# A change to a kernel

A Trainium2 kernel in Tile for eight cores. Each change is traced through the code before it is run; then its result is given, and at the end why.

## The inputs

From the reference program:

~~~python
D_MODEL = 2048
BATCH = 1
SEQ = 512
DEPTH = 1
HEAD_DIM = 128
ATTN_HEADS = 8
ATTN_KV_HEADS = 2
ATTN_WIDTH = ATTN_HEADS * HEAD_DIM
KV_WIDTH = ATTN_KV_HEADS * HEAD_DIM
DN_HEADS = 8
DN_KEY_DIM = 128
DN_VAL_DIM = 128
DN_KEY_WIDTH = DN_HEADS * DN_KEY_DIM
DN_VAL_WIDTH = DN_HEADS * DN_VAL_DIM
MIX_WIDTH = ATTN_WIDTH + DN_VAL_WIDTH
N_DIR = 2
DN_QKV_WIDTH = 2 * DN_KEY_WIDTH + DN_VAL_WIDTH
IN_WIDTH = ATTN_WIDTH + 2 * KV_WIDTH + DN_QKV_WIDTH + DN_VAL_WIDTH + 2 * N_DIR * DN_HEADS
SHORT_CONV = 3
FFN_CONV = 3
D_FF = 5632
GRID_W = 64
ROPE_THETA = 10000.0
Q_BLOCK = 128
DN_CHUNK = 64
NORM_EPS = 1e-6
N_MOD = 6
kernel_name = "hymba_axial_gqa_gated_deltanet_convffn_adaln"
_drawn_inputs = setup_float32
def setup_float32(seed: int = 0) -> dict:
    key = jax.random.key(0)
    ks = jax.random.split(key, 17)
    f32 = jnp.float32
    nrm = lambda k_, shape, s: jax.random.normal(k_, shape, f32) * s
    x = jax.random.normal(ks[0], (BATCH, SEQ, D_MODEL), f32)
    c = jax.random.normal(ks[1], (BATCH, D_MODEL), f32)
    w_ada = nrm(ks[2], (DEPTH, D_MODEL, N_MOD * D_MODEL), D_MODEL ** -0.5)
    b_ada = nrm(ks[3], (DEPTH, N_MOD * D_MODEL), 0.02)
    w_in = nrm(ks[4], (DEPTH, D_MODEL, IN_WIDTH), D_MODEL ** -0.5)
    attn_q_norm = 1.0 + nrm(ks[5], (DEPTH, HEAD_DIM), 0.02)
    attn_k_norm = 1.0 + nrm(ks[6], (DEPTH, HEAD_DIM), 0.02)
    dn_conv_w = nrm(ks[7], (DEPTH, SHORT_CONV, DN_QKV_WIDTH), SHORT_CONV ** -0.5)
    dn_A_log = jnp.log(jax.random.uniform(ks[8], (DEPTH, N_DIR, DN_HEADS), f32, 1.0, 16.0))
    dt = jnp.exp(jax.random.uniform(ks[9], (DEPTH, N_DIR, DN_HEADS), f32,
                                    float(np.log(1e-3)), float(np.log(1e-1))))
    dn_dt_bias = dt + jnp.log(-jnp.expm1(-dt))
    dn_norm_w = 1.0 + nrm(ks[10], (DEPTH, DN_VAL_DIM), 0.02)
    w_out = nrm(ks[11], (DEPTH, MIX_WIDTH, D_MODEL), MIX_WIDTH ** -0.5)
    w_up = nrm(ks[12], (DEPTH, D_MODEL, 2 * D_FF), D_MODEL ** -0.5)
    w_ffn_conv = nrm(ks[13], (DEPTH, FFN_CONV, 2 * D_FF), FFN_CONV ** -0.5)
    b_ffn_conv = nrm(ks[14], (DEPTH, 2 * D_FF), 0.02)
    w_down = nrm(ks[15], (DEPTH, D_FF, D_MODEL), D_FF ** -0.5)
    final_norm = 1.0 + nrm(ks[16], (D_MODEL,), 0.02)
    return {"x": x, "c": c, "w_ada": w_ada, "b_ada": b_ada, "w_in": w_in,
            "attn_q_norm": attn_q_norm, "attn_k_norm": attn_k_norm, "dn_conv_w": dn_conv_w,
            "dn_A_log": dn_A_log, "dn_dt_bias": dn_dt_bias, "dn_norm_w": dn_norm_w,
            "w_out": w_out, "w_up": w_up, "w_ffn_conv": w_ffn_conv, "b_ffn_conv": b_ffn_conv,
            "w_down": w_down, "final_norm": final_norm}
def setup_float32(seed=0):
    import zlib
    import numpy as np
    out = dict(_drawn_inputs(seed))
    spreads = {}
    factors = {'attn_q_norm': 8.0,
     'attn_k_norm': 8.0,
     'dn_norm_w': 7.012,
     'b_ffn_conv': 4.912,
     'final_norm': 2.906}
    for name, (base, spread) in spreads.items():
        noise = np.random.default_rng([zlib.crc32(name.encode()), seed]).standard_normal(out[name].shape)
        drawn = base * np.exp(spread * noise) if base else spread * noise
        out[name] = __import__('jax').numpy.asarray(drawn.astype(out[name].dtype))
    for name, factor in factors.items():
        out[name] = (out[name] * factor).astype(out[name].dtype)
    return out
def setup_inputs():
    return {k: jnp.asarray(v).astype(jnp.bfloat16) for k, v in setup_float32(0).items()}
~~~

## The kernel

This version passes the check below.

~~~python
import math
import ml_dtypes
import numpy as np
import concourse.bass as bass
from concourse import mybir
AF = mybir.ActivationFunctionType
ALU = mybir.AluOpType
BF = mybir.dt.bfloat16
F32 = mybir.dt.float32
MUL, ADD, SUB, MAX, MIN = ALU.mult, ALU.add, ALU.subtract, ALU.max, ALU.min
P = 128
S = 512
D = 2048
KT = 16
EPS = 1e-6
HD = 128
FW = 704
AW = 1024
KVW = 256
HOFF = KT * 2 * 704 * 2
KB = 1024
UPSEG = ((0, 704, 0), (640, 704, 704), (0, 640, 768))
def upcol(i):
    return i * P if i < 5 else (768 + (i - 5) * P if i < 10 else 640)
def input_shard_spec():
    return {"w_down": (None, ("core_a", "core_b", "hbm"), None)}
def _consts():
    i = np.arange(P)
    k, j = i[:, None], i[None, :]
    blk = 16
    kb, jb = k // blk, j // blk
    c = {}
    c["ident"] = (k == j)
    c["ones"] = np.ones((P, P))
    c["cmF"] = (k > j)
    c["cmB"] = (k < j)
    c["triF"] = (k <= j)
    c["triB"] = (k >= j)
    c["negF"] = np.where(k > j, -30000.0, 0.0)
    c["negB"] = np.where(k < j, -30000.0, 0.0)
    c["bdF"] = (kb == jb) & (k < j)
    c["bdB"] = (kb == jb) & (k > j)
    c["obF"] = kb < jb
    c["obB"] = kb > jb
    rot = np.zeros((P, P))
    for base in (0, 64):
        for a in range(32):
            rot[base + 32 + a, base + a] = -1.0
            rot[base + a, base + 32 + a] = 1.0
    c["rot"] = rot
    c["bsum"] = (k % 16) == (j % 16)
    names = list(c)
    arr = np.concatenate([np.asarray(c[n], np.float32) for n in names], axis=1)
    pos = np.arange(S)
    inv = 10000.0 ** (-np.arange(0, 64, 2, dtype=np.float32) / 64.0)
    ar = (pos // 64).astype(np.float32)[:, None] * inv
    ac = (pos % 64).astype(np.float32)[:, None] * inv
    cosT = np.concatenate([np.cos(ar), np.cos(ar), np.cos(ac), np.cos(ac)], 1).T
    sinT = np.concatenate([np.sin(ar), np.sin(ar), np.sin(ac), np.sin(ac)], 1).T
    sel = np.zeros((P, 2, 32), np.float32)
    for s_ in range(8):
        for q in range(16):
            for e in range(2):
                sel[s_ * 16 + q, e, e * 16 + q] = 1.0
    arr = np.concatenate([arr, sel.reshape(P, 64), cosT, sinT], axis=1)
    return names, arr.astype(ml_dtypes.bfloat16)
M2K = {"P1": "w1", "Q1": "w2", "OT": "w4", "G1": "w5", "N": "w0", "NT": "w1", "H1": "w2", "NT2": "w3", "N2": "w5",
       "HH": "x0", "zv": "x1", "nw": "x2", "qdec": "x3", "Aq": "x4", "kdec": "x5",
       "Q2": "x6", "P2": "x7", "Q4": "x8", "P4": "x9", "G2": "x10", "Q8": "x11", "G4": "x12", "G8": "x13",
       "EB1": "x8", "EQ1": "x9", "EOT": "x10", "H2": "x6", "NT4": "x7",
       "ET": "x14", "zk": "x15", "keg": "x16", "ktv": "x17"}
M2K = {k: (v[0], int(v[1:])) for k, v in M2K.items()}
WOFF = {"dk": 84, "dq": 88, "dv": 92, "av": 96, "ak": 100, "aq": 104, "dz": 108, "gt": 112}
SILU, LNEXP = "silu_and_others", "natural_log_exp_and_others"
def kernel(tc, ins, outs):
    nc = tc.nc
    ctx_pools = []
    def pool(name, bufs=1, psum=False):
        g = tc.psum_pool(name=name, bufs=bufs) if psum else tc.sbuf_pool(name=name, bufs=bufs)
        p = g.__enter__()
        ctx_pools.append(g)
        return p
    pid = nc.sync.partition_id()
    vpid = nc.vector.partition_id()
    cst = pool("cst")
    M = pool("M")
    wk = pool("wk")
    psA = pool("psA", 3, True)
    psB = pool("psB", 3, True)
    psH = pool("psH", 1, True)
    psO = pool("psO", 1, True)
    dn = pool("dn")
    PS = {"mm": psA, "t": psB, "h": psH, "o": psO}
    def mt_(name, shape, off, dt=BF):
        return M.tile(shape, dt, name=name, offset=int(off * KB))
    def mm(out, lhsT, rhs, start=True, stop=True):
        return nc.tensor.matmul(out, lhsT, rhs, start=start, stop=stop)
    NOSYNC = mybir.DependencyInfo(mybir.DependencyClass.NoSync, mybir.DependencyReason.DATA)
    table = {"cur": None, "pre": None, "since": []}
    def use_table(need):
        if table["cur"] == need:
            return
        p = nc.scalar.preload_act_table_set(need)
        for i in table["since"]:
            tc.add_manual_dep(p.ins, i.ins.name, NOSYNC, reason="act table order")
        if table["pre"] is not None:
            tc.add_manual_dep(p.ins, table["pre"].ins.name, NOSYNC, reason="act table order")
        table.update(cur=need, pre=p, since=[])
    def act(out, in_, f, **kw):
        need = {AF.Silu: SILU, AF.Exp: LNEXP, AF.Ln: LNEXP}.get(f)
        if need:
            use_table(need)
        i = nc.scalar.activation(out, in_, f, **kw)
        if need:
            tc.add_manual_dep(i.ins, table["pre"].ins.name, NOSYNC, reason="act table order")
            table["since"].append(i)
        return i
    def after(i, *prev):
        for p in prev:
            tc.add_manual_dep(i.ins, p.ins.name, NOSYNC, reason="queue order")
        return i
    def warm(n, rhs, tag, *prev):
        ps = bankf(tag)
        for _ in range(n):
            i = after(mm(ps[:], ident, rhs), *prev)
        return i
    lastld = [None]
    def load(out, in_):
        i = nc.sync.dma_start(out=out, in_=in_)
        if lastld[0] is not None:
            tc.add_manual_dep(i.ins, lastld[0].ins.name, NOSYNC, reason="load order")
        lastld[0] = i
        return i
    def bankf(tag="mm"):
        return PS[tag].tile([P, S], F32, name=tag, tag=tag)
    def bankh(tag="t"):
        return PS[tag].tile([P, 1024], BF, name=tag, tag=tag)
    V = nc.vector
    G = nc.gpsimd
    flip = [0]
    def evac(out, in_):
        flip[0] ^= 1
        if flip[0]:
            V.tensor_copy(out, in_)
        else:
            act(out, in_, AF.Copy)
    use_table(SILU)
    names, arr = _consts()
    NCONST = arr.shape[1]
    cdram = nc.inline_tensor(arr, name="kconsts")
    ctile = cst.tile([P, len(names) * P + 64], BF, name="ctile")
    C = {n: ctile[:, i * P:(i + 1) * P] for i, n in enumerate(names)}
    o0 = len(names) * P
    sel = ctile[:, o0:o0 + 64].rearrange("p (j m) -> p j m", j=2)
    o1 = o0 + 64
    rope = mt_("rope", [P, 2 * S], 74)
    cosT, sinT = rope[:, 0:S], rope[:, S:2 * S]
    identt = cst.tile([P, P], BF, name="identt")
    ident = identt[:]
    bs16 = C["bsum"][:, 0:16]
    GRP = [list(range(8))]
    modr = cst.tile([32, P], F32, name="modr")
    mod2r = cst.tile([64, P], F32, name="mod2r")
    kvall = mt_("kvall", [P, 8, 2 * P], 76)
    x_in = ins["x"]
    crow = cst.tile([KT, P], BF, name="crow")
    load(crow[:], ins["c"][0].rearrange("(k p) -> k p", p=P))
    nc.scalar.dma_start(out=identt[:], in_=cdram[:, 0:P])
    badaR = cst.tile([6, 256], BF, name="badaR")
    xt = mt_("xt", [P, 4, D], 121)
    for t in range(3):
        load(xt[:, t, :], x_in[0, t * P:(t + 1) * P, :])
        if t == 0:
            load(badaR[:], ins["b_ada"][0].rearrange("(j r c) -> j r c", j=6, r=8)[:, bass.ds(pid, 1), :].squeeze(1))
    wada_v = ins["w_ada"][0].rearrange("(k p) (j r c) -> p k j r c", p=P, j=6, r=8)
    ada_t = {}
    def load_ada(j, off):
        ada_t[j] = mt_(f"ada{j}", [P, KT, 256], off)
        load(ada_t[j][:], wada_v[:, :, j, bass.ds(pid, 1), :].squeeze(2))
    load_ada(1, 137)
    load_ada(0, 145)
    load(xt[:, 3, :], x_in[0, 3 * P:4 * P, :])
    win = ins["w_in"][0].rearrange("(k p) c -> p k c", p=P)
    QKV0 = AW + 2 * KVW
    Z0 = QKV0 + 3072
    G0 = Z0 + 1024
    wq = {}
    def load_w(name, base, idx, n=P, after=None):
        t = mt_("w_" + name, [P, KT, n], WOFF[name])
        if after is not None:
            V.tensor_copy(t[0:1, 0, 0:1], after)
        load(t[:], win[:, :, bass.ds(idx * n + base, n)] if idx is not None else win[:, :, base:base + n])
        wq[name] = t
    load_w("gt", G0, None, 32)
    rowsT = cst.tile([P, P], BF, name="rowsT")
    V.memset(rowsT[:], 0.0)
    load(rowsT[0:9, :], ins["dn_conv_w"][0].rearrange("t (a h c) -> (t a) h c", a=3, h=8)[:, bass.ds(pid, 1), :].squeeze(1))
    load(rowsT[9:10, :], ins["attn_q_norm"][0:1, :])
    load(rowsT[10:11, :], ins["attn_k_norm"][0:1, :])
    dtb = cst.tile([P, 16], BF, name="dtb")
    load(dtb[:], ins["dn_dt_bias"].rearrange("a b c -> a (b c)").to_broadcast([P, 16]))
    alog = cst.tile([P, 16], BF, name="alog")
    load(alog[:], ins["dn_A_log"].rearrange("a b c -> a (b c)").to_broadcast([P, 16]))
    identf = cst.tile([P, P], F32, name="identf")
    V.tensor_copy(identf[:], ident)
    cc_g = tc.collective(replica_groups=GRP, shared_outs=[modr[:], kvall[:], mod2r[:]], sems=3)
    cc = cc_g.__enter__()
    def allgather(cc, dst, src, pat, sem, acq):
        inc = cc.remote_dma_broadcast_einops(dst, src, remote_sem=sem, repeat=pat)
        cc.wait_inc(sem, inc, acquire=[acq])
    def alltoall(cc, dst, src, pat, sem, acq):
        inc = cc.remote_dma_broadcast_einops(dst, src, remote_sem=sem, rearrange=pat)
        cc.wait_inc(sem, inc, acquire=[acq])
    pt = bankh()
    nc.tensor.transpose(pt[:, 0:KT], crow[:], ident[0:KT, 0:KT])
    cT = cst.tile([P, KT], BF, name="cT")
    act(cT[:], pt[:, 0:KT], AF.Silu)
    use_table(LNEXP)
    def mod_send(js, nm, recv, sem, tag):
        n = len(js) * 2
        m = cst.tile([P, n], F32, name=nm)
        ps = PS[tag].tile([P, n], F32, name=tag, tag=tag)
        for a, j in enumerate(js):
            for t in range(2):
                for k in range(KT):
                    mm(ps[:, a * 2 + t:a * 2 + t + 1], ada_t[j][:, k, t * P:(t + 1) * P], cT[:, k:k + 1], k == 0, k == KT - 1)
        for a, j in enumerate(js):
            V.tensor_tensor(m[:, a * 2:a * 2 + 2], ps[:, a * 2:a * 2 + 2], bview[:, j, :], ADD)
        ps = PS[tag].tile([n, P], F32, name=tag, tag=tag)
        last = nc.tensor.transpose(ps[:], m[:], identf[:])
        mt = cst.tile([n, P], F32, name=nm + "t")
        V.tensor_copy(mt[:], ps[:])
        allgather(cc, recv[:], mt[:], "R f p -> S (R f) p", sem, recv[:])
        return mt, last
    def mod_recv(n, recv, tag):
        ps = PS[tag].tile([P, 8, n], F32, name=tag, tag=tag)
        nc.tensor.transpose(ps[:].rearrange("p r f -> p (r f)"), recv[:], identf[0:8 * n, 0:8 * n])
        return ps
    ss = cst.tile([P, 8], F32, name="ss")
    rx = cst.tile([P, 4], F32, name="rx")
    hn1 = mt_("hn1", [P, KT, S], 0)
    HX = 1152
    def x_norm(t):
        junk = mt_("junk", [P, D], 24)
        act(junk[:, 0:HX], xt[:, t, 0:HX], AF.Square, accum_out=ss[:, 2 * t:2 * t + 1])
        junk2 = mt_("junk2", [P, D], 28)
        V.scalar_tensor_tensor(junk2[:, HX:D], xt[:, t, HX:D], 1.0, xt[:, t, HX:D], MUL, MUL, accum_out=ss[:, 2 * t + 1:2 * t + 2])
        V.tensor_tensor(rx[:, t:t + 1], ss[:, 2 * t:2 * t + 1], ss[:, 2 * t + 1:2 * t + 2], ADD)
        act(rx[:, t:t + 1], rx[:, t:t + 1], AF.Ln, scale=1.0 / D, bias=epsc(nc, cst, EPS))
        act(rx[:, t:t + 1], rx[:, t:t + 1], AF.Exp, scale=-0.5)
        V.tensor_scalar(xt[:, t, :], xt[:, t, :], rx[:, t:t + 1], None, MUL)
        for k2 in range(2):
            pt = bankh("mm")
            for u in range(8):
                k = k2 * 8 + u
                i = nc.tensor.transpose(pt[:, u * P:(u + 1) * P], xt[:, t, k * P:(k + 1) * P], ident)
                if t == 3:
                    after(i, wlast)
            evac(hn1[:, k2 * 8:k2 * 8 + 8, t * P:(t + 1) * P], pt[:].rearrange("p (u c) -> p u c", u=8))
    for t in range(3):
        x_norm(t)
    pt = bankh()
    nc.tensor.transpose(pt[:, 0:6], badaR[:, 0:128], ident[0:6, 0:6])
    nc.tensor.transpose(pt[:, 6:12], badaR[:, 128:256], ident[0:6, 0:6])
    badaT = cst.tile([P, 12], F32, name="badaT")
    V.tensor_copy(badaT[:], pt[:, 0:12])
    bview = badaT[:].rearrange("p (t j) -> p j t", t=2)
    mod1t, mlast = mod_send([1, 0], "mod1", modr, cc.sems[0], "h")
    wlast = warm(6, xt[:, 0, 0:S], "o", mlast)
    x_norm(3)
    hold = mod1t[0:1, 0:1]
    load_w("dk", QKV0 + 1024, pid, after=hold)
    load(ctile[:], cdram[:, 0:o1])
    load_w("dq", QKV0, pid)
    load_w("dv", QKV0 + 2048, pid)
    kvh = pid // 4
    load_w("ak", AW, kvh)
    load_w("av", AW + KVW, kvh)
    ropek = mt_("ropek", [P, 2 * P], 30)
    load(ropek[:, 0:P], cdram[:, bass.ds((pid % 4) * P + o1, P)])
    load(ropek[:, P:2 * P], cdram[:, bass.ds((pid % 4) * P + o1 + S, P)])
    load(rope[:], cdram[:, o1:o1 + 2 * S])
    load_w("aq", 0, pid)
    load_w("dz", Z0, pid)
    nwb = cst.tile([P, P], BF, name="nwb")
    load(nwb[:], ins["dn_norm_w"][0:1, :].to_broadcast([P, P]))
    load_ada(2, 60)
    wout = mt_("wout", [P, 2, D], 113)
    load(wout[:], ins["w_out"][0].rearrange("(u r p) c -> p u r c", u=2, r=8)[:, :, bass.ds(pid, 1), :].squeeze(2))
    xown = mt_("xown", [64, D], 80)
    xv = x_in[0].rearrange("(t r q) c -> t r q c", t=4, r=8)
    for t in range(4):
        load(xown[t * 16:(t + 1) * 16, :], xv[t, bass.ds(pid, 1), :, :].squeeze(0))
    load_ada(4, 36)
    load_ada(3, 44)
    load_ada(5, 52)
    modp = mod_recv(4, modr, "h")
    sc1 = cst.tile([P, KT], F32, name="sc1")
    sh1 = cst.tile([P, KT], F32, name="sh1")
    V.tensor_scalar(sc1[:].rearrange("p (r t) -> p r t", t=2), modp[:, :, 0:2], 1.0, None, ADD)
    V.tensor_copy(sh1[:].rearrange("p (r t) -> p r t", t=2), modp[:, :, 2:4])
    for k in range(KT):
        if k % 3 == 1:
            act(hn1[:, k, :], hn1[:, k, :], AF.Identity, scale=sc1[:, k:k + 1], bias=sh1[:, k:k + 1])
        else:
            V.tensor_scalar(hn1[:, k, :], hn1[:, k, :], sc1[:, k:k + 1], sh1[:, k:k + 1], MUL, ADD)
    pt = bankh()
    nc.tensor.transpose(pt[:, 0:P], rowsT[:], ident)
    vec = cst.tile([P, 12], F32, name="vec")
    V.tensor_copy(vec[:], pt[:, 0:12])
    pj = {}
    def proj(n):
        pj[n] = bankf()
        for k in range(KT):
            mm(pj[n][:], wq[n][:, k, :], hn1[:, k, :], k == 0, k == KT - 1)
    def proj_tok(n, tag="mm"):
        pp = bankf(tag)
        for t in range(4):
            for k in range(KT):
                mm(pp[:, t * P:(t + 1) * P], hn1[:, k, t * P:(t + 1) * P], wq[n][:, k, :], k == 0, k == KT - 1)
        return pp
    pg = PS["h"].tile([P, 4, 32], F32, name="h", tag="h")
    for t in range(4):
        for k in range(KT):
            mm(pg[:, t, :], hn1[:, k, t * P:(t + 1) * P], wq["gt"][:, k, :], k == 0, k == KT - 1)
    proj("dk")
    y = mt_("gy", [P, 4, 32], 19, F32)
    V.tensor_scalar(y[:, :, 0:16], pg[:, :, 0:16], -1.0, None, MUL)
    V.tensor_tensor(y[:, :, 16:32], pg[:, :, 16:32], dtb[:].unsqueeze(1).to_broadcast([P, 4, 16]), ADD)
    ya = mt_("gya", [P, 4, 32], 19.5, F32)
    V.scalar_tensor_tensor(ya[:], y[:], -1.0, y[:], MUL, MAX)
    expA = dn.tile([P, 16], F32, name="expA")
    act(expA[:], alog[:], AF.Exp)
    act(ya[:], ya[:], AF.Exp, scale=-1.0)
    act(ya[:], ya[:], AF.Ln, bias=1.0)
    V.scalar_tensor_tensor(y[:], y[:], 0.0, ya[:], MAX, ADD)
    bg = mt_("bg", [P, 2, 4, 16], 20, F32)
    act(bg[:, 0], y[:, :, 0:16], AF.Exp, scale=-1.0)
    V.scalar_tensor_tensor(bg[:, 1], y[:, :, 16:32], -1.0, expA[:].unsqueeze(1).to_broadcast([P, 4, 16]), MUL, MUL)
    beta = dn.tile([P, 2, 4], F32, name="beta")
    gb = dn.tile([P, 2, 4], BF, name="gb")
    for d in range(2):
        V.tensor_copy(gb[:, d, :].unsqueeze(2), bg[:, 1, :, bass.ds(vpid + d * 8, 1)])
        V.tensor_copy(beta[:, d, :].unsqueeze(2), bg[:, 0, :, bass.ds(vpid + d * 8, 1)])
    gbf = dn.tile([P, 2, 4], F32, name="gbf")
    V.tensor_copy(gbf[:], gb[:])
    def conv_silu(a, n):
        cdg = mt_("cdg", [P, 3, P], {"dk": 22.5, "dq": 23.25, "dv": 32}[n])
        for i in range(3):
            V.tensor_scalar(cdg[:, i, :], ident, vec[:, i * 3 + a:i * 3 + a + 1], None, MUL)
        xc = wk.tile([P, S], BF, name="xc", tag="xg", bufs=2)
        if n == "dk":
            V.tensor_copy(xc[:], pj[n][:])
        else:
            act(xc[:], pj[n][:], AF.Copy)
        pc_ = bankf()
        mm(pc_[:], cdg[:, 1, :], xc[:], True, False)
        mm(pc_[:, 1:S], cdg[:, 0, :], xc[:, 0:S - 1], False, False)
        mm(pc_[:, 0:S - 1], cdg[:, 2, :], xc[:, 1:S], False, True)
        o = mt_("sl_" + n, [P, S], 16 + a)
        act(o[:], pc_[:], AF.Silu)
        return o
    def l2n(src, name, off, cadd, tag="t"):
        sq = wk.tile([P, S], BF, name="sq", tag="sq", bufs=2)
        V.tensor_tensor(sq[:], src[:], src[:], MUL)
        pn = bankf(tag)
        mm(pn[:], C["ones"], sq[:])
        rr = wk.tile([P, S], F32, name="rr", tag="ctmp", bufs=3)
        act(rr[:], pn[:], AF.Ln, bias=epsc(nc, cst, EPS))
        rb = wk.tile([P, S], BF, name="rb", tag="rb", bufs=2)
        act(rb[:], rr[:], AF.Exp, scale=-0.5, bias=epsc(nc, cst, cadd))
        o = mt_(name, [P, S], off)
        V.tensor_tensor(o[:], src[:], rb[:], MUL)
        return o
    def m2k(nm):
        where, slot = M2K[nm]
        return mt_(nm, [P, 2, 4, P], {"w": 84, "x": 121}[where] + slot * 2)
    DIRS = ("F", "B")
    OTHER = ("B", "F")
    slk = conv_silu(1, "dk")
    kn = l2n(slk, "kn", 90, 0.0)
    pc = PS["h"].tile([P, 16], F32, name="h", tag="h")
    mm(pc[:, 0:4], C["triF"], gb[:, 0, :])
    mm(pc[:, 4:8], C["triB"], gb[:, 1, :])
    mm(pc[:, 8:16], C["ones"], gb[:].rearrange("p d n -> p (d n)"))
    gct = dn.tile([P, 16], F32, name="gct")
    V.tensor_copy(gct[:], pc[:])
    dif = dn.tile([P, 8], F32, name="dif")
    V.tensor_tensor(dif[:], gct[:, 8:16], gct[:, 0:8], SUB)
    egc = dn.tile([P, 24], F32, name="egc")
    act(egc[:, 0:16], gct[:], AF.Exp)
    act(egc[:, 16:24], dif[:], AF.Exp)
    ET = m2k("ET")
    egr = []
    for d in range(2):
        tg = mt_("tg", [P, 4, P], 133 + 2 * d)
        for n in range(4):
            V.tensor_scalar(tg[:, n, :], C["tri" + DIRS[d]], gbf[:, d, n:n + 1], None, MUL)
        tgf = tg[:].rearrange("p n c -> p (n c)")
        pe = bankf("h")
        mm(pe[:], C["cm" + DIRS[d]], tgf, True, False)
        mm(pe[:].rearrange("p (n c) -> p n c", n=4), ident, C["neg" + DIRS[d]].unsqueeze(1).to_broadcast([P, 4, P]), False, True)
        act(ET[:, d].rearrange("p n c -> p (n c)"), pe[:], AF.Exp)
        pe = bankf("o")
        mm(pe[:], C["ones"], tgf)
        e = mt_(f"egr{d}", [P, S], 20.5 + d)
        act(e[:], pe[:], AF.Exp)
        egr.append(e)
    EB1, EQ1, EOT = m2k("EB1"), m2k("EQ1"), m2k("EOT")
    ETb = m2k("G8")
    for d in range(2):
        for n in range(4):
            V.tensor_scalar(ETb[:, d, n, :], ET[:, d, n, :], beta[:, d, n:n + 1], None, MUL)
    pt = bankh("h")
    for d in range(2):
        for n in range(4):
            o = (d * 4 + n) * P
            nc.tensor.transpose(pt[:, o:o + P], ETb[:, d, n, :], ident)
    ptv = pt[:].rearrange("p (d n c) -> p d n c", d=2, n=4)
    for d in range(2):
        bdm = C["bd" + DIRS[d]].unsqueeze(1).to_broadcast([P, 4, P])
        bdt = C["bd" + OTHER[d]].unsqueeze(1).to_broadcast([P, 4, P])
        obt = C["ob" + OTHER[d]].unsqueeze(1).to_broadcast([P, 4, P])
        V.tensor_tensor(EB1[:, d], ETb[:, d], bdm, MUL)
        V.tensor_tensor(EQ1[:, d], ptv[:, d], bdt, MUL)
        V.tensor_tensor(EOT[:, d], ptv[:, d], obt, MUL)
    kk = bankf("t")
    for n in range(4):
        c = slice(n * P, (n + 1) * P)
        mm(kk[:, c], kn[:, c], kn[:, c])
    kkb = wk.tile([P, S], BF, name="kkb", tag="xg", bufs=2)
    act(kkb[:], kk[:], AF.Copy)
    kk4 = kkb[:].rearrange("p (n c) -> p n c", n=4)
    P1, Q1, OT, G1 = m2k("P1"), m2k("Q1"), m2k("OT"), m2k("G1")
    idb = ident.unsqueeze(1).to_broadcast([P, 4, P])
    for d in range(2):
        V.tensor_tensor(P1[:, d], kk4, EB1[:, d], MUL)
        V.tensor_tensor(Q1[:, d], kk4, EQ1[:, d], MUL)
    for d in range(2):
        V.tensor_tensor(G1[:, d], idb, P1[:, d], SUB)
        V.tensor_tensor(OT[:, d], kk4, EOT[:, d], MUL)
    def prod(dst, L, Rr, add=None):
        for d in range(2):
            ps = bankf("t")
            if add is not None and d == 1:
                mm(ps[:], ident, add[:, d].rearrange("p n c -> p (n c)"), True, False)
            for n in range(4):
                mm(ps[:, n * P:(n + 1) * P], L[:, d, n, :], Rr(n) if callable(Rr) else Rr[:, d, n, :], add is None or d == 0, (n == 3) if add is not None and d == 1 else True)
            o = dst[:, d].rearrange("p n c -> p (n c)")
            if d == 0 and add is not None:
                V.tensor_tensor(o, ps[:], add[:, d].rearrange("p n c -> p (n c)"), ADD)
            elif d == 0:
                V.tensor_copy(o, ps[:])
            else:
                act(o, ps[:], AF.Copy)
        return dst
    ktv = mt_("ktv", [P, 8, P], 155)
    keg, kdec = m2k("keg"), m2k("kdec")
    Q2 = prod(m2k("Q2"), P1, Q1)
    P2 = prod(m2k("P2"), Q1, P1)
    pt = bankh("h")
    for n in range(4):
        nc.tensor.transpose(pt[:, n * P:(n + 1) * P], kn[:, n * P:(n + 1) * P], ident)
    V.tensor_copy(ktv[:, 0:4, :].rearrange("p n c -> p (n c)"), pt[:, 0:S])
    for d in range(2):
        for n in range(4):
            V.tensor_scalar(keg[:, d, n, :], ktv[:, n, :], egc[:, d * 4 + n:d * 4 + n + 1], None, MUL)
            G.tensor_scalar(kdec[:, d, n, :], ktv[:, n, :], egc[:, 16 + d * 4 + n:16 + d * 4 + n + 1], None, MUL)
    Q4 = prod(m2k("Q4"), P2, Q2)
    P4 = prod(m2k("P4"), Q2, P2)
    G2 = prod(m2k("G2"), Q2, G1, add=G1)
    Q8 = prod(m2k("Q8"), P4, Q4)
    G4 = prod(m2k("G4"), Q4, G2, add=G2)
    G8 = prod(m2k("G8"), Q8, G4, add=G4)
    NN = prod(m2k("N"), OT, G8)
    NT = prod(m2k("NT"), G8, OT)
    H1 = m2k("H1")
    for d in range(2):
        V.tensor_tensor(H1[:, d], idb, NN[:, d], SUB)
    NT2 = prod(m2k("NT2"), NN, NT)
    N2 = prod(m2k("N2"), NT, NN)
    H2 = prod(m2k("H2"), NT2, H1, add=H1)
    NT4 = prod(m2k("NT4"), N2, NT2)
    HH = prod(m2k("HH"), NT4, H2, add=H2)
    proj("dq")
    proj("dv")
    slq = conv_silu(0, "dq")
    slv = conv_silu(2, "dv")
    qn = l2n(slq, "qn", 33, math.log(128 ** -0.5), "h")
    pt = bankh("h")
    for n in range(4):
        nc.tensor.transpose(pt[:, n * P:(n + 1) * P], slv[:, n * P:(n + 1) * P], ident)
    V.tensor_copy(ktv[:, 4:8, :].rearrange("p n c -> p (n c)"), pt[:, 0:S])
    qk = bankf("h")
    for n in range(4):
        c = slice(n * P, (n + 1) * P)
        mm(qk[:, c], kn[:, c], qn[:, c])
    Aq = m2k("Aq")
    qdec = m2k("qdec")[:].rearrange("p d n c -> p d (n c)")
    for d in range(2):
        V.tensor_tensor(Aq[:, d].rearrange("p n c -> p (n c)"), qk[:], ET[:, d].rearrange("p n c -> p (n c)"), MUL)
        G.tensor_tensor(qdec[:, d], qn[:], egr[d][:], MUL)
    def norm_rope(pp, n, gi, cos, sin, out):
        sq = wk.tile([P, S], BF, name="sq", tag="sq", bufs=2)
        act(sq[:, 0:n], pp, AF.Square)
        xg = wk.tile([P, S], BF, name="xg", tag="xg", bufs=2)
        V.tensor_scalar(xg[:, 0:n], pp, vec[:, gi:gi + 1], None, MUL)
        pn = bankf()
        mm(pn[:, 0:n], C["ones"], sq[:, 0:n])
        rr = wk.tile([P, S], F32, name="rr", tag="ctmp", bufs=3)
        act(rr[:, 0:n], pn[:, 0:n], AF.Ln, scale=1.0 / HD, bias=epsc(nc, cst, EPS))
        rb = wk.tile([P, S], BF, name="rb", tag="rb", bufs=2)
        act(rb[:, 0:n], rr[:, 0:n], AF.Exp, scale=-0.5)
        pr = bankf()
        mm(pr[:, 0:n], C["rot"], xg[:, 0:n])
        t1 = wk.tile([P, S], BF, name="t1", tag="t1", bufs=2)
        V.tensor_tensor(t1[:, 0:n], pr[:, 0:n], sin, MUL)
        t2 = wk.tile([P, S], BF, name="t2", tag="rb", bufs=2)
        G.tensor_tensor(t2[:, 0:n], xg[:, 0:n], cos, MUL)
        V.tensor_tensor(t1[:, 0:n], t1[:, 0:n], t2[:, 0:n], ADD)
        V.tensor_tensor(out, t1[:, 0:n], rb[:, 0:n], MUL)
    hn1q = mt_("hn1q", [P, KT, P], 24)
    V.tensor_copy(hn1q[:], hn1[:, :, bass.ds((vpid % 4) * P, P)])
    pkv = PS["mm"].tile([P, 2 * P], F32, name="mm", tag="mm")
    for k in range(KT):
        mm(pkv[:, 0:P], wq["ak"][:, k, :], hn1q[:, k, :], k == 0, k == KT - 1)
    for k in range(KT):
        mm(pkv[:, P:2 * P], hn1q[:, k, :], wq["av"][:, k, :], k == 0, k == KT - 1)
    kvs = cst.tile([P, 2 * P], BF, name="kvs")
    act(kvs[:, P:2 * P], pkv[:, P:2 * P], AF.Copy)
    norm_rope(pkv[:, 0:P], P, 10, ropek[:, 0:P], ropek[:, P:2 * P], kvs[:, 0:P])
    allgather(cc, kvall[:], kvs[:], "R p f -> S p R f", cc.sems[1], kvall[:])
    zv = prod(m2k("zv"), G8, lambda n: ktv[:, 4 + n, :])
    zk = prod(m2k("zk"), G8, keg)
    nw = m2k("nw")
    for d in range(2):
        ps = bankf("t")
        for n in range(4):
            mm(ps[:, n * P:(n + 1) * P], zk[:, d, n, :], HH[:, d, n, :])
        o = nw[:, d].rearrange("p n c -> p (n c)")
        if d == 0:
            V.tensor_scalar(o, ps[:], -1.0, None, MUL)
        else:
            act(o, ps[:], AF.Copy, scale=-1.0)
    ro = {n: mt_("ro_" + n, [P, S], o) for n, o in (("ak", 68), ("aq", 69))}
    av = dn.tile([P, 4, P], BF, name="av")
    cpk = V.tensor_copy(ro["ak"][:].rearrange("p (r c) -> p r c", r=4), kvall[:, bass.ds((vpid // 4) * 4, 4), 0:P])
    cpv = V.tensor_copy(av[:], kvall[:, bass.ds((vpid // 4) * 4, 4), P:2 * P])
    oF = bankf("o")
    st = [None, None]
    stb = [None, None]
    for step in range(4):
        for d in range(2):
            n = step if d == 0 else 3 - step
            c = slice(n * P, (n + 1) * P)
            pv = PS["t"].tile([P, P], F32, name="t", tag="t")
            mm(pv[:], HH[:, d, n, :], zv[:, d, n, :], True, step == 0)
            if step > 0:
                mm(pv[:], nw[:, d, n, :], stb[d][:], False, True)
            vn = dn.tile([P, P], BF, name="vn", tag=f"vn{d}", bufs=2)
            vi = V.tensor_scalar(vn[:], pv[:], beta[:, d, n:n + 1], None, MUL)
            if step == 1 and d == 1:
                after(vi, cpk, cpv)
            if step < 3:
                pss = PS["t"].tile([P, P], F32, name="t", tag="t")
                mm(pss[:], kdec[:, d, n, :], vn[:])
                nst = dn.tile([P, P], F32, name="st", tag=f"st{d}", bufs=2)
                nsb = dn.tile([P, P], BF, name="stb", tag=f"stb{d}", bufs=2)
                if step == 0:
                    V.tensor_copy(nsb[:], pss[:])
                    act(nst[:], pss[:], AF.Copy)
                else:
                    gl = egc[:, 8 + d * 4 + n:8 + d * 4 + n + 1]
                    V.scalar_tensor_tensor(nsb[:], st[d][:], gl, pss[:], MUL, ADD)
                    if step < 2:
                        V.scalar_tensor_tensor(nst[:], st[d][:], gl, pss[:], MUL, ADD)
            if step > 0:
                mm(oF[:, c], qdec[:, d, c], stb[d][:], False, False)
            mm(oF[:, c], Aq[:, d, n, :], vn[:], step == 0 and d == 0, step == 3 and d == 1)
            if step < 3:
                st[d], stb[d] = nst, nsb
    wu_v = ins["w_up"][0].rearrange("(k p) (u r c) -> p k u r c", p=P, u=2, r=8)
    KA = 7
    wupA = mt_("wupA", [P, KA, 2 * FW], 16)
    V.tensor_copy(wupA[0:1, 0, 0:1], kvs[0:1, 0:1])
    for lo, hi, o in UPSEG:
        load(wupA[:, :, o:o + hi - lo], wu_v[:, 0:KA, 0 if o == 0 else 1, bass.ds(pid, 1), lo:hi].squeeze(2))
    ffR = cst.tile([4, 2 * FW], BF, name="ffR")
    wfc = ins["w_ffn_conv"][0].rearrange("t (u r c) -> t u r c", u=2, r=8)
    bfc = ins["b_ffn_conv"].rearrange("o (u r c) -> o u r c", u=2, r=8)
    for lo, hi, o in UPSEG:
        u = 0 if o == 0 else 1
        load(ffR[0:3, o:o + hi - lo], wfc[:, u, bass.ds(pid, 1), lo:hi].squeeze(1))
        load(ffR[3:4, o:o + hi - lo], bfc[:, u, bass.ds(pid, 1), lo:hi].squeeze(1))
    fnb = cst.tile([32, 1024], BF, name="fnb")
    fnv = ins["final_norm"].rearrange("(e o c) -> e o c", e=2, o=1)
    for e in range(2):
        load(fnb[e * 16:(e + 1) * 16, :], fnv[e].to_broadcast([16, 1024]))
    proj("aq")
    norm_rope(pj["aq"][:], S, 9, cosT, sinT, ro["aq"][:])
    mod2t, _ = mod_send([2, 4, 3, 5], "mod2", mod2r, cc.sems[2], "h")
    cc_g.__exit__(None, None, None)
    Pm = mt_("Pm", [P, 4, S], 70)
    mx = dn.tile([P, 4], F32, name="mx")
    sm = dn.tile([P, 4], F32, name="sm")
    scl = HD ** -0.5
    for t in range(4):
        ps = bankf()
        mm(ps[:], ro["aq"][:, t * P:(t + 1) * P], ro["ak"][:])
        V.reduce_max(mx[:, t:t + 1], ps[:], axis=mybir.AxisListType.X)
        V.tensor_scalar(mx[:, t:t + 1], mx[:, t:t + 1], -scl, None, MUL)
        act(Pm[:, t, :], ps[:], AF.Exp, scale=scl, bias=mx[:, t:t + 1], accum_out=sm[:, t:t + 1])
        V.reciprocal(sm[:, t:t + 1], sm[:, t:t + 1])
        V.tensor_scalar(Pm[:, t, :], Pm[:, t, :], sm[:, t:t + 1], None, MUL)
    so = dn.tile([P, 4], F32, name="so")
    for t in range(4):
        sq = wk.tile([P, P], BF, name="sqo", tag="sqo", bufs=2)
        act(sq[:], oF[:, t * P:(t + 1) * P], AF.Square, accum_out=so[:, t:t + 1])
    act(so[:], so[:], AF.Ln, scale=1.0 / HD, bias=epsc(nc, cst, EPS))
    act(so[:], so[:], AF.Exp, scale=-0.5)
    mod2p = mod_recv(8, mod2r, "h")
    m2 = cst.tile([P, 4, KT], F32, name="m2")
    V.tensor_copy(m2[:].rearrange("p a (r t) -> p a r t", t=2), mod2p[:].rearrange("p r (a t) -> p a r t", a=4))
    V.tensor_scalar(m2[:, 1, :], m2[:, 1, :], 1.0, None, ADD)
    gt1, sc2, sh2, gt2 = [m2[:, a, :] for a in range(4)]
    def row_bcast(dst, col, tag, after):
        for q in range(4):
            ps = bankf(tag)
            for u in range(4):
                m = q * 4 + u
                b_ = mm(ps[:, u * P:(u + 1) * P], col[:, m:m + 1].to_broadcast([P, P]), ident)
                tc.add_manual_dep(b_.ins, after.ins.name, NOSYNC, reason="after the exchanges")
            act(dst[:, q * S:(q + 1) * S], ps[:], AF.Copy)
    pz = proj_tok("dz", "t")
    zc = wk.tile([P, S], F32, name="zc", tag="ctmp", bufs=3)
    V.tensor_scalar(zc[:], pz[:], -40.0, None, MAX)
    zs = dn.tile([P, 4, P], BF, name="zs")
    V.tensor_tensor(zs[:], pz[:].rearrange("p (t c) -> p t c", t=4), nwb[:].unsqueeze(1).to_broadcast([P, 4, P]), MUL)
    act(zc[:], zc[:], AF.Exp, scale=-1.0)
    act(zc[:], zc[:], AF.Ln, bias=1.0)
    zg = wk.tile([P, S], BF, name="zg", tag="rb", bufs=2)
    act(zg[:], zc[:], AF.Exp, scale=-1.0)
    V.tensor_tensor(zs[:].rearrange("p t c -> p (t c)"), zs[:].rearrange("p t c -> p (t c)"), zg[:], MUL)
    PT = mt_("PT", [P, 4, S], 74)
    for k2 in range(2):
        pt = bankh("mm")
        for u in range(2):
            kb = k2 * 2 + u
            for t in range(4):
                nc.tensor.transpose(pt[:, u * S + t * P:u * S + (t + 1) * P], Pm[:, t, kb * P:(kb + 1) * P], ident)
        evac(PT[:, k2 * 2:k2 * 2 + 2, :].rearrange("p a b -> p (a b)"), pt[:])
    po = bankf()
    for kb in range(4):
        mm(po[:], av[:, kb, :], PT[:, kb, :], kb == 0, kb == 3)
    mixT = [cst.tile([P, S], BF, name=f"mixT{i}") for i in range(2)]
    V.tensor_copy(mixT[0][:], po[:])
    mixo = dn.tile([P, 4, P], BF, name="mixo")
    pt = bankh("t")
    for t in range(4):
        V.scalar_tensor_tensor(mixo[:, t, :], oF[:, t * P:(t + 1) * P], so[:, t:t + 1], zs[:, t, :], MUL, MUL)
        nc.tensor.transpose(pt[:, t * P:(t + 1) * P], mixo[:, t, :], ident)
    V.tensor_copy(mixT[1][:], pt[:, 0:S])
    hT = cst.tile([P, KT, 64], F32, name="hT")
    pt = bankh("h")
    for m in range(KT):
        nc.tensor.transpose(pt[:, m * 64:(m + 1) * 64], xown[:, m * P:(m + 1) * P], ident[0:64, 0:64])
    V.tensor_copy(hT[:].rearrange("p m t -> p (m t)"), pt[:])
    ffc = cst.tile([P, 11, 4], F32, name="ffc")
    pt = PS["mm"].tile([P, 11, 4], BF, name="mm", tag="mm")
    for i in range(11):
        nc.tensor.transpose(pt[:, i, :], ffR[:, upcol(i):upcol(i) + P], ident[0:4, 0:4])
    V.tensor_copy(ffc[:], pt[:])
    wupB = mt_("wupB", [P, KT - KA, 2 * FW], 16 + KA * 2.75)
    V.tensor_copy(wupB[0:1, 0, 0:1], mod2t[0:1, 0:1])
    for lo, hi, o in UPSEG:
        load(wupB[:, :, o:o + hi - lo], wu_v[:, KA:KT, 0 if o == 0 else 1, bass.ds(pid, 1), lo:hi].squeeze(2))
    finO = [mt_(f"finO{t}", [P, D], 84 + 4 * t) for t in range(4)]
    hnr = mt_("hnr", [P, 4, 8, KT, 16], 0)
    with tc.collective(replica_groups=GRP, shared_outs=[*[f[:] for f in finO], hnr[:]], sems=8) as cc:
        def out_tile(t):
            dpo = mt_("dpoO", [P, D], 60 + 4 * t)
            for q in range(4):
                ps = bankf(("mm", "t")[q % 2])
                for i in range(2):
                    mm(ps[:], mixT[i][:, t * P:(t + 1) * P], wout[:, i, q * S:(q + 1) * S], i == 0, i == 1)
                evac(dpo[:, q * S:(q + 1) * S], ps[:])
            alltoall(cc, finO[t][:], dpo[:], "R (S q) c -> S (R q) c", cc.sems[t], finO[t][:])
        def out_reduce(t):
            ph = PS["mm"].tile([P, KT, 16], F32, name="mm", tag="mm")
            for m in range(KT):
                i0 = mm(ph[:, m, :], finO[t][:, m * P:(m + 1) * P], bs16)
            hv = hT[:, :, t * 16:(t + 1) * 16]
            hg = mt_("hg", [P, KT, 16], 141 + t, F32)
            V.tensor_tensor(hg[:], ph[:], gt1.unsqueeze(2).to_broadcast([P, KT, 16]), MUL)
            i3 = V.tensor_tensor(hv, hv, hg[:], ADD)
            hsq = mt_("hsq", [P, KT, 16], 133 + t)
            hs = mt_("hs", [P, KT, 16], 137 + t, F32)
            i1 = act(hsq[:], hv, AF.Square)
            i2 = G.tensor_tensor(hs[:], hv, sc2.unsqueeze(2).to_broadcast([P, KT, 16]), MUL)
            return hsq, hs, (i0, i1, i3)
        def norm2(t, hsq, hs, own, nxt):
            pn = PS["h"].tile([P, 16], F32, name="h", tag="h")
            for m in range(KT):
                after(mm(pn[:], C["ones"], hsq[:, m, :], m == 0, m == KT - 1), nxt[0])
            rh = wk.tile([P, 16], F32, name="rh", tag="rh", bufs=2)
            act(rh[:], pn[:], AF.Ln, scale=1.0 / D, bias=epsc(nc, cst, EPS))
            act(rh[:], rh[:], AF.Exp, scale=-0.5)
            after(V.tensor_tensor(hs[:], hs[:], rh[:].unsqueeze(1).to_broadcast([P, KT, 16]), MUL), nxt[2])
            hn2 = mt_("hn2", [P, KT, 16], 82 + 0.5 * t)
            V.tensor_tensor(hn2[:], hs[:], sh2.unsqueeze(2).to_broadcast([P, KT, 16]), ADD)
            allgather(cc, hnr[:, t].rearrange("p r k q -> p r (k q)"), hn2[:].rearrange("p k q -> p (k q)"), "R p f -> S p R f", cc.sems[4 + t], hnr[:, t])
        for t in range(4):
            out_tile(t)
        r = [out_reduce(0), out_reduce(1)]
        norm2(0, *r[0], r[1][2])
        r.append(out_reduce(2))
        norm2(1, *r[1], r[2][2])
        r.append(out_reduce(3))
        norm2(2, *r[2], r[3][2])
        norm2(3, *r[3], r[3][2])
    wdn = mt_("wdn", [P, 6, D], 60)
    load(wdn[:, 0:5, :], ins["w_down"][0][0:640, :].rearrange("(k p) c -> p k c", p=P))
    load(wdn[0:64, 5, :], ins["w_down"][0][640:704, :])
    G.memset(wdn[64:128, 5, :], 0.0)
    hb = mt_("hb", [P, 4, 8, 2, 16], 127)
    hT5 = hT[:].rearrange("p (e m) (t q) -> p t m e q", e=2, t=4)
    gT = mt_("gT", [P, 6, S], 121)
    G.memset(gT[64:128, 5, :], 0.0)
    tagc = [0]
    TAGS = ("mm", "mm", "mm", "t", "t", "t", "o", "h")
    def nbank():
        tg_ = TAGS[tagc[0] % 8]
        tagc[0] += 1
        return bankf(tg_)
    def up_k(ps, i, k):
        o = ps[:].rearrange("p (t r q) -> p t r q", t=4, r=8)
        w = wupA[:, k] if k < KA else wupB[:, k - KA]
        mm(o, w[:, upcol(i):upcol(i) + P], hnr[:, :, :, k, :], k == 0, k == KT - 1)
    def conv_tile(ps, i):
        w = [ffc[:, i, a:a + 1] for a in range(4)]
        tmp = wk.tile([P, S], F32, name="ctmp", tag="ctmp", bufs=3)
        act(tmp[:], ps[:], AF.Identity, scale=w[1], bias=w[3])
        V.scalar_tensor_tensor(tmp[:, 1:S], ps[:, 0:S - 1], w[0], tmp[:, 1:S], MUL, ADD)
        V.scalar_tensor_tensor(tmp[:, 0:S - 1], ps[:, 1:S], w[2], tmp[:, 0:S - 1], MUL, ADD)
        return tmp
    ups = {}
    first = (0, 5, 10, 1)
    for i in first:
        ups[i] = bankf("o" if i == 1 else "t")
    for t in range(4):
        for i in first:
            for k in range(KT):
                w = wupA[:, k] if k < KA else wupB[:, k - KA]
                fm = mm(ups[i][:, t * P:(t + 1) * P].rearrange("p (r q) -> p r q", r=8), w[:, upcol(i):upcol(i) + P], hnr[:, t, :, k, :], k == 0 and t == 0, k == KT - 1 and t == 3)
    for t in range(4):
        hc = G.tensor_copy(hb[:, t], hT5[:, t])
        tc.add_manual_dep(hc.ins, fm.ins.name, NOSYNC, reason="after the exchanges")
    gt2h = cst.tile([P, KT], BF, name="gt2h")
    V.tensor_copy(gt2h[:], gt2)
    gt2b = cst.tile([P, D], BF, name="gt2b")
    row_bcast(gt2b, gt2h, "h", fm)
    def up_tile(i):
        if i not in ups:
            ups[i] = nbank()
            for k in range(KT):
                up_k(ups[i], i, k)
        return ups[i]
    for i in (0, 10, 1, 2, 3, 4):
        if i == 10:
            tl = conv_tile(up_tile(10), 10)
            sg = wk.tile([P, S], BF, name="sg", tag="sq", bufs=2)
            act(sg[0:64, :], tl[0:64, :], AF.Silu)
            V.tensor_tensor(gT[0:64, 5, :], sg[0:64, :], tl[64:128, :], MUL)
            continue
        tg_ = conv_tile(up_tile(i), i)
        sg = wk.tile([P, S], BF, name="sg", tag="sq", bufs=2)
        act(sg[:], tg_[:], AF.Silu)
        tv_ = conv_tile(up_tile(5 + i), 5 + i)
        V.tensor_tensor(gT[:, i, :], sg[:], tv_[:], MUL)
    use_table(LNEXP)
    for k in (0, 5, 1, 2, 3, 4):
        V.tensor_tensor(wdn[:, k, :], wdn[:, k, :], gt2b[:], MUL)
    fin = [mt_(f"fin{t}", [P, D], 96 + 4 * t) for t in range(4)]
    gat = [mt_(f"gat{t}", [32, 8, 1024], (16, 32, 0, 141)[t]) for t in range(4)]
    with tc.collective(replica_groups=GRP, shared_outs=[*[f[:] for f in fin], *[g_[:] for g_ in gat]], sems=8) as cc:
        def down(t):
            dpo = mt_("dpo", [P, D], 133 + (t % 2) * 4)
            pss = [bankf(("mm", "t", "mm", "t")[q]) for q in range(4)]
            korder = (0, 5, 1, 2, 3, 4)
            for q in range(4):
                for j, k in enumerate(korder):
                    mm(pss[q][:], gT[:, k, t * P:(t + 1) * P], wdn[:, k, q * S:(q + 1) * S], j == 0, j == 5)
                evac(dpo[:, q * S:(q + 1) * S], pss[q][:])
            alltoall(cc, fin[t][:], dpo[:], "R (S q) c -> S (R q) c", cc.sems[t], fin[t][:])
        def finish(t):
            s1 = wk.tile([32, 2], F32, name="s1", tag="s1", bufs=2)
            prs = []
            for u in range(2):
                htag = "mm" if t == 3 else ("h", "o")[u]
                pr = PS[htag].tile([32, S], F32, name=htag, tag=htag)
                prs.append(pr)
                for m in range(4):
                    mm(pr[:, m * P:(m + 1) * P], hb[:, t, u * 4 + m].rearrange("p e q -> p (e q)"), ident, m == 0, False)
                for e in range(2):
                    mm(pr[:], sel[:, e, :], fin[t][:, e * 1024 + u * S:e * 1024 + (u + 1) * S], False, e == 1)
                jk = wk.tile([32, S], BF, name="jk", tag="sq", bufs=2)
                act(jk[:], pr[:], AF.Square, accum_out=s1[:, u:u + 1])
            sb = wk.tile([32, 4], BF, name="sb", tag="sb", bufs=2)
            V.tensor_copy(sb[:, 0:2], s1[:])
            V.tensor_tensor(sb[:, 2:4], s1[:], sb[:, 0:2], SUB)
            p1 = PS["t"].tile([32, 1], F32, name="t", tag="t")
            for u in range(4):
                mm(p1[:], C["bsum"][0:32, 0:32], sb[:, u:u + 1], u == 0, u == 3)
            r1 = wk.tile([32, 1], F32, name="r1", tag="r1", bufs=2)
            act(r1[:], p1[:], AF.Ln, scale=1.0 / D, bias=epsc(nc, cst, EPS)[0:32, :])
            act(r1[:], r1[:], AF.Exp, scale=-0.5)
            ob = mt_("ob", [32, 1024], 129 + (t % 2) * 2)
            for u in range(2):
                V.scalar_tensor_tensor(ob[:, u * S:(u + 1) * S], prs[u][:], r1[:], fnb[:, u * S:(u + 1) * S], MUL, MUL)
            return ob
        def gather(t, ob):
            gt = gat[t][:]
            allgather(cc, gt, ob[:], "R p f -> S p R f", cc.sems[4 + t], gt)
            ov = outs[0][0, t * P:(t + 1) * P, :].rearrange("(r q) (e c) -> e q r c", r=8, e=2)
            for e in range(2):
                eng = nc.sync if e == 0 else nc.scalar
                eng.dma_start(out=ov[e], in_=gat[t][e * 16:(e + 1) * 16])
        down(0)
        down(1)
        gather(0, finish(0))
        down(2)
        gather(1, finish(1))
        down(3)
        gather(2, finish(2))
        gather(3, finish(3))
    for g in reversed(ctx_pools):
        g.__exit__(None, None, None)
_EPS = {}
def epsc(nc, cst, val):
    key = (id(nc), val)
    if key not in _EPS:
        t = cst.tile([P, 1], F32, name=f"eps{len(_EPS)}")
        nc.vector.memset(t[:], val)
        _EPS[key] = t
    return _EPS[key][:]
~~~

## The check

Each version is built for the chip and then run in the instruction-level simulator with its race detector on. The run must end, and the outputs must be finite and agree with the reference within bounds. A version can fail by a data race, a semaphore race, a deadlock, NaN or inf, wrong values, a read of memory that it has not written, or a refusal by the build. The simulator fills memory that was never written with NaN and refuses most reads of bytes that still belong to an earlier tile. Tile gives a tile its slot at its first write; tiles of one tag take their slots in the order in which the code first writes them, while other ready work may be reordered; a deadlock over slots is found when the kernel is built.

## Change 1, to the kernel above

~~~diff
--- before.py
+++ after.py
@@ -232,9 +232,10 @@
         V.tensor_copy(mt[:], ps[:])
         allgather(cc, recv[:], mt[:], "R f p -> S (R f) p", sem, recv[:])
         return mt, last
+    wl = [None]
     def mod_recv(n, recv, tag):
         ps = PS[tag].tile([P, 8, n], F32, name=tag, tag=tag)
-        nc.tensor.transpose(ps[:].rearrange("p r f -> p (r f)"), recv[:], identf[0:8 * n, 0:8 * n])
+        wl[0] = nc.tensor.transpose(ps[:].rearrange("p r f -> p (r f)"), recv[:], identf[0:8 * n, 0:8 * n])
         return ps
     ss = cst.tile([P, 8], F32, name="ss")
     rx = cst.tile([P, 4], F32, name="rx")
@@ -254,9 +255,18 @@
             for u in range(8):
                 k = k2 * 8 + u
                 i = nc.tensor.transpose(pt[:, u * P:(u + 1) * P], xt[:, t, k * P:(k + 1) * P], ident)
-                if t == 3:
-                    after(i, wlast)
-            evac(hn1[:, k2 * 8:k2 * 8 + 8, t * P:(t + 1) * P], pt[:].rearrange("p (u c) -> p u c", u=8))
+                after(i, wl[0] if t == 3 else w0)
+            if t < 3:
+                evac(hn1[:, k2 * 8:k2 * 8 + 8, t * P:(t + 1) * P], pt[:].rearrange("p (u c) -> p u c", u=8))
+            else:
+                for u in range(8):
+                    k = k2 * 8 + u
+                    o = hn1[:, k, t * P:(t + 1) * P]
+                    if u % 5 in (1, 3):
+                        act(o, pt[:, u * P:(u + 1) * P], AF.Identity, scale=sc1[:, k:k + 1], bias=sh1[:, k:k + 1])
+                    else:
+                        V.tensor_scalar(o, pt[:, u * P:(u + 1) * P], sc1[:, k:k + 1], sh1[:, k:k + 1], MUL, ADD)
+    w0 = warm(12, xt[:, 0, 0:S], "o")
     for t in range(3):
         x_norm(t)
     pt = bankh()
@@ -266,8 +276,6 @@
     V.tensor_copy(badaT[:], pt[:, 0:12])
     bview = badaT[:].rearrange("p (t j) -> p j t", t=2)
     mod1t, mlast = mod_send([1, 0], "mod1", modr, cc.sems[0], "h")
-    wlast = warm(6, xt[:, 0, 0:S], "o", mlast)
-    x_norm(3)
     hold = mod1t[0:1, 0:1]
     load_w("dk", QKV0 + 1024, pid, after=hold)
     load(ctile[:], cdram[:, 0:o1])
@@ -299,11 +307,14 @@
     sh1 = cst.tile([P, KT], F32, name="sh1")
     V.tensor_scalar(sc1[:].rearrange("p (r t) -> p r t", t=2), modp[:, :, 0:2], 1.0, None, ADD)
     V.tensor_copy(sh1[:].rearrange("p (r t) -> p r t", t=2), modp[:, :, 2:4])
+    warm(4, xt[:, 0, 0:S], "o", mlast)
     for k in range(KT):
+        o = hn1[:, k, 0:3 * P]
         if k % 3 == 1:
-            act(hn1[:, k, :], hn1[:, k, :], AF.Identity, scale=sc1[:, k:k + 1], bias=sh1[:, k:k + 1])
+            act(o, o, AF.Identity, scale=sc1[:, k:k + 1], bias=sh1[:, k:k + 1])
         else:
-            V.tensor_scalar(hn1[:, k, :], hn1[:, k, :], sc1[:, k:k + 1], sh1[:, k:k + 1], MUL, ADD)
+            V.tensor_scalar(o, o, sc1[:, k:k + 1], sh1[:, k:k + 1], MUL, ADD)
+    x_norm(3)
     pt = bankh()
     nc.tensor.transpose(pt[:, 0:P], rowsT[:], ident)
     vec = cst.tile([P, 12], F32, name="vec")
~~~

### Trace

1. Hunks in order.
   - Hunk 1: adds the list `wl`; `mod_recv` stores its PE transpose in `wl[0]` (PSUM tag passed in, source `recv`).
   - Hunk 2: in `x_norm`, every transpose gets a NoSync edge, to `wl[0]` for t = 3 and to `w0` otherwise. The t = 3 drain writes `hn1[:, k, 384:512]` straight from PSUM with `sc1`/`sh1`. `w0 = warm(12, ..., "o")` is added before the loop.
   - Hunk 3: removes `wlast` and the early `x_norm(3)`.
   - Hunk 4: adds `warm(4, ..., "o", mlast)`, cuts the modulation to columns 0:384, and calls `x_norm(3)` after it. `x_norm(3)` touches `junk` (24 KiB), `junk2` (28 KiB), `xt`, `ss`, `rx`, tag "mm" and `hn1`.

2. Names. Is each bound before use? `w0` is set before `x_norm(0)`. `wl[0]` is set by `modp = mod_recv(4, modr, "h")`, and `sc1` and `sh1` follow it; all three precede the moved `x_norm(3)`. The only reader of `wlast` was the removed line. The second `mod_recv` comes after the last `x_norm`. Names close.

3. Warm-up of 12. `warm` takes the single "o" bank ([P,512] fp32, 2 KiB) and issues `mm(ps[:], ident, rhs)` with default start and stop. `identt` and `xt[:, 0, :]` are loaded earlier. `V.tensor_scalar(xt[:, t, :], ...)` later rewrites row 0; that write after read is on tracked tiles, so Tile puts a wait on it. The result is never read. The later `warm(4)` takes "o" next and reads the scaled row, which is finite. `egr` takes "o" after that. No holder of "o" waits on a later one.

4. The NoSync edges. All link PE instructions, so they fix queue order only; the Trainium skill's TensorE page says matmuls start and complete in program order. For t = 0, `w0` needs only `xt` row 0 and the identity. For t = 3, `wl[0]` needs `modr`, whose send sits in `mod_send` and needs `ada1`, `ada0`, `cT` and `badaT`, not row 3 of `xt`. Every core sends before it needs the receive, so no cycle runs through the exchange.

5. Arithmetic. The first modulation trip, k = 0, is VectorE on `hn1[:, 0, 0:384]`; k = 1 is `act` Identity; k = 15 is VectorE. These cover t = 0, 1, 2. For t = 3, `k2` = 0 and u = 0..7 give k = 0..7; `k2` = 1 gives k = 8..15. `u % 5 in (1, 3)` picks u = 1, 3, 6 for ScalarE and the rest go to VectorE. Each applies the same `sc1[:, k]` and `sh1[:, k]` once, with output columns 384:512. No column is modulated twice or left raw, and one bf16 rounding is removed. `proj` and `pg` read all of `hn1` after both writers in trace order.

6. Operands. `pt` is [P,1024] bf16, one 2 KiB bank. Both engines read bf16 from PSUM at even addresses, which the PSUM page permits, with [P,1] fp32 scalars and SBUF output. Does ScalarE reading beside VectorE in one bank collide? The hardware would raise an error even for two reads, but Tile orders any two engines on one bank within a tensor. The slices share one tile, so the hazard closes.

7. Activation tables. The Ln and Exp of `x_norm(3)` still trace after `use_table(LNEXP)` and before the first Silu in `conv_silu`. They enter `table["since"]`, so the next preload follows them. Identity and Square force no load.

8. Fixed addresses. `xt` spans 121–137 KiB and now lives longer. Its successors, `HH` at 121 and `tg` at 133, need projections or gates computed from the full `hn1`, so they come after `x_norm(3)` by data. `junk` at 24–28 meets `hn1q` (24–28), which copies the finished `hn1`. Both are safe.

9. `junk2` spans 28–32 KiB, and `ropek` is `[P, 256]` bf16 at 30–30.5 KiB. The t = 3 write covers columns 1152:2048, bytes 30.25–32 KiB, exactly on `ropek[:, P:2 * P]`. The `ropek` load now stands before `x_norm(3)` in the code. Can `ropek` take the bytes first? If so, `junk2` waits for the release of `ropek`, whose last reader is `norm_rope(pkv[:, 0:P], ...)`. That needs `hn1q`, then `hn1` columns 384:512, then `rx[:, 3]`, then the `junk2` instruction: a closed loop and a deadlock over slots.

10. Which first write is met first? The two tiles have different names, so no tag order binds them. Slots are taken at first write as scheduled, not as coded. The kernel shows this itself: `kn` sits at 90 KiB inside `w_dq` (88–92), yet `proj("dq")` is written after it. The order of `junk2` and `ropek` therefore follows readiness.

11. Readiness of `junk2`(3). Its square needs `xt[:, 3, :]`, loaded directly after `ada0`, and a free `junk2`; it has no edge to `wl[0]` or `sc1`. Row 3 is 512 KiB, about 1.5 µs behind `ada0` at the DMA page's rates. Readiness of `ropek`: its load is chained behind the `w_dk` load, which waits for `V.tensor_copy(t[0:1, 0, 0:1], after)`, reading `mod1t`. `mod1t` needs the 32 one-column products of j = 0 with their weight loads after `ada0`, about 3 µs at 107 ns per 128-column load, then VectorE adds, a transpose and a copy. The loads of `ctile`, `dq`, `dv`, `ak` and `av` issue before it too.

12. Is VectorE free then? It has the drains of three `x_norm` calls, whose rows arrive before the 2 MiB of `ada1` and `ada0` (roughly 6 µs). The 12 cold warm matmuls cost some 5 µs on PE early and delay those drains, but the squares need no PE. During the mod products VectorE has little else, so `junk2`(3) should be placed before the hold copy, and `ropek` then waits only for a short-lived tile. The margin is a few microseconds of the scheduler's model; no edge enforces it. A scheduler emitting in pure code order would deadlock here, but the placement of `kn` argues that it does not.

13. PSUM "mm" has three slots: six tiles for t = 0..2, two for t = 3, then `proj("dk")`. The t = 3 tiles drain once `sc1` and `sh1` exist, which need no "mm" tile. No loop arises.

14. Weighing. Values, operands, tables and bank order close. The riskiest new access is the `junk2` write of `x_norm(3)` over the `ropek` bytes. It is closed, by schedule only, by `load_w("dk", ..., after=hold)`, which keeps the `ropek` load behind `mod1t`, while the square needs only row 3. The forecast is a pass, and the one fault left open would appear as a slot deadlock at build.

Verdict before the run: it passes the check (chance of passing: 68 in 100).

### Result

The version deadlocked.

~~~text
concourse.bass_interp.DeadlockException: Deadlock detected!
Tile junk2_411 (needed by I-412, InstTensorScalarPtr from kernel.py::248) is waiting for a slot of tag 'offset=28672 bytes=4096 bufs=1 align_bytes=32' of pool 'M' (bufs=1); live tiles on the bytes of that tag's free slots: ropek_357.
If tiles on the same bytes must be live at the same time, give one of them other bytes, for example with offset= or a larger ring window.
Core 0, ins I-413, InstTensorTensor from kernel.py::249 deadlocked waiting for instruction I-412, InstTensorScalarPtr from kernel.py::248 to complete in instruction I-413
Core 0, ins I-414, InstActivation from kernel.py::113 deadlocked waiting for instruction I-413, InstTensorTensor from kernel.py::249 to complete in instruction I-414
Core 0, ins I-415, InstActivation from kernel.py::113 deadlocked waiting for instruction I-414, InstActivation from kernel.py::113 to complete in instruction I-415
Core 0, ins I-416, InstTensorScalarPtr from kernel.py::252 deadlocked waiting for instruction I-412, InstTensorScalarPtr from kernel.py::248 to complete in instruction I-416
Core 0, ins I-416, InstTensorScalarPtr from kernel.py::252 deadlocked waiting for instruction I-415, InstActivation from kernel.py::113 to complete in instruction I-416
Core 0, ins I-418, InstMatmult from kernel.py::257 deadlocked waiting for instruction I-416, InstTensorScalarPtr from kernel.py::252 to complete in instruction I-418
Core 0, ins I-419, InstMatmult from kernel.py::257 deadlocked waiting for instruction I-416, InstTensorScalarPtr from kernel.py::252 to complete in instruction I-419
Core 0, ins I-419, InstMatmult from kernel.py::257 deadlocked waiting for instruction I-418, InstMatmult from kernel.py::257 to start in instruction I-419
Core 0, ins I-420, InstMatmult from kernel.py::257 de
~~~

## Trying a fix

Step 9 found this loop: junk2_411 wants 4096 bytes from 28672, while ropek_357, placed at 30 KiB, is live. Step 10 wrongly dismissed it: overlapping offset tiles keep first-write program order. Moving ropek preserves the late x_norm(3) and the load order.

~~~diff
--- before.py
+++ after.py
@@ -285,5 +285,5 @@
     load_w("ak", AW, kvh)
     load_w("av", AW + KVW, kvh)
-    ropek = mt_("ropek", [P, 2 * P], 30)
+    ropek = mt_("ropek", [P, 2 * P], 34)
     load(ropek[:, 0:P], cdram[:, bass.ds((pid % 4) * P + o1, P)])
     load(ropek[:, P:2 * P], cdram[:, bass.ds((pid % 4) * P + o1 + S, P)])
~~~

The 512 bytes of ropek now span 34 to 34.5 KiB, clear of junk2 at 28 to 32, cdg at 32 to 32.75, qn at 33 to 34 and ada4 from 36. Only wupA, 16 to 35.25 KiB, covers them later; its first write already follows kvs, hence the last reader of ropek. No other load between the old and new x_norm(3) overlaps its scratch. A hidden scheduling or numerical fault remains the main risk. Chance of passing: 87 in 100.

The patched version passed the check.

The pass confirms that separating the two byte ranges ends the slot deadlock and that no second fault appears in the check; the patched version was not run on a chip. It is a cure and gives up nothing of the change. The forecast's "Only wupA" is false: `gat[1]`, at 32 to 48 KiB, covers those bytes later too. Writing the `ropek` loads after `x_norm(3)` would be another place to mend, not run here, at the cost of the load order.

## Why change 1 failed

The deciding rule is Tile's: of overlapping tiles placed by offset, the first writes keep program order, and each waits for the last use of the tiles written earlier on its bytes. In the passing kernel the same two offsets stood, but `x_norm(3)` came before the `ropek` loads, so `junk2` could be released first. In change 1 the `ropek` loads stand above `x_norm(3)`, so `junk2` waits for the last use of `ropek`, which needs `hn1` columns that `x_norm(3)` writes only after its `junk2` instruction.

On a chip. The build stops while the instructions are being ordered, so no program exists and nothing reaches a chip.

The trace in hindsight. Step 9 found the circle; steps 10 and 12 closed it wrongly, and step 14 repeats that closure. Step 10 took `kn` inside `w_dq` as proof that "Slots are taken at first write as scheduled, not as coded". There the load of `w_dq` also precedes `kn` in the code, and `kn` merely waits while `proj("dq")`, which does not need `kn`, runs ahead. That shows a later reader overtaking, not a later first write taking the bytes. `ropek` has no such independent reader.

Step 12 then rested on a microsecond estimate of readiness, which cannot change whose first write comes first on shared bytes.

A smaller slip: step 5's "one bf16 rounding is removed" is false, because copying the bf16 `pt` into bf16 `hn1` rounded nothing.

To carry over. When a block that writes a fixed-offset scratch tile is moved below the first write of a tile overlapping its bytes, check whether any use of that tile depends on the moved block; if one does, an estimate of which write is ready first does not close the circle.
